# A change to a kernel

A Trainium2 kernel in Tile. Each change is traced through the code before it is run; then its result is given, and at the end why.

## The inputs

From the reference program:

~~~python
D_MODEL = 2048
BATCH = 1
SEQ = 256
DEPTH = 2
MEM_LEN = 256
N_HEADS = 12
MIX_WIDTH = 3 * D_MODEL // 4
HEAD_DIM = MIX_WIDTH // N_HEADS
DIFF_QK_DIM = HEAD_DIM // 2
N_KV_HEADS = 4
GQA_GROUP = N_HEADS // N_KV_HEADS
KV_WIDTH = N_KV_HEADS * HEAD_DIM
WINDOW = 128
BLOCK = 128
N_MEM_HEADS = 4
MEM_WIDTH = D_MODEL - MIX_WIDTH
MEM_HEAD_DIM = MEM_WIDTH // N_MEM_HEADS
D_FF = 4 * D_MODEL
N_BUCKETS = 32
MAX_DISTANCE = 128
RMS_EPS = 1e-6
NEG_INF = -1e30
N_LAYERS_A = (DEPTH + 1) // 2
N_LAYERS_B = DEPTH // 2
IN_A = 3 * MIX_WIDTH + MEM_WIDTH
IN_B = MIX_WIDTH + 2 * KV_WIDTH + MEM_WIDTH
kernel_name = "hybrid_diffattn_swa_sink_memxattn_encoder"
_drawn_inputs = setup_inputs
def setup_inputs(seed: int = 0) -> dict:
    key = jax.random.key(seed)
    ks = jax.random.split(key, 26)
    f32 = jnp.float32
    def w(k, shape, fan_in):
        return jax.random.normal(k, shape, f32) * fan_in ** -0.5
    def gain(k, shape):
        return 1.0 + 0.05 * jax.random.normal(k, shape, f32)
    x = jax.random.normal(ks[0], (BATCH, SEQ, D_MODEL), f32)
    mem = jax.random.normal(ks[1], (BATCH, MEM_LEN, D_MODEL), f32)
    offset = jax.random.randint(ks[2], (BATCH, 1), 0, 1024, dtype=jnp.int32)
    positions = offset + jnp.arange(SEQ, dtype=jnp.int32)[None, :]
    return {
        "x": x,
        "mem": mem,
        "positions": positions,
        "rel_bias": 0.5 * jax.random.normal(ks[3], (N_BUCKETS, N_HEADS), f32),
        "norm_attn": gain(ks[4], (DEPTH, D_MODEL)),
        "norm_mem": gain(ks[5], (DEPTH, D_MODEL)),
        "norm_mlp": gain(ks[6], (DEPTH, D_MODEL)),
        "w_in_a": w(ks[7], (N_LAYERS_A, D_MODEL, IN_A), D_MODEL),
        "a_q_norm": gain(ks[8], (N_LAYERS_A, DIFF_QK_DIM)),
        "a_k_norm": gain(ks[9], (N_LAYERS_A, DIFF_QK_DIM)),
        "a_lambda_q1": 0.1 * jax.random.normal(ks[10], (N_LAYERS_A, DIFF_QK_DIM), f32),
        "a_lambda_k1": 0.1 * jax.random.normal(ks[11], (N_LAYERS_A, DIFF_QK_DIM), f32),
        "a_lambda_q2": 0.1 * jax.random.normal(ks[12], (N_LAYERS_A, DIFF_QK_DIM), f32),
        "a_lambda_k2": 0.1 * jax.random.normal(ks[13], (N_LAYERS_A, DIFF_QK_DIM), f32),
        "a_subln": gain(ks[14], (N_LAYERS_A, HEAD_DIM)),
        "w_in_b": w(ks[15], (N_LAYERS_B, D_MODEL, IN_B), D_MODEL),
        "b_q_norm": gain(ks[16], (N_LAYERS_B, HEAD_DIM)),
        "b_k_norm": gain(ks[17], (N_LAYERS_B, HEAD_DIM)),
        "b_sink": 0.5 * jax.random.normal(ks[18], (N_LAYERS_B, N_HEADS), f32),
        "w_mem_kv": w(ks[19], (DEPTH, D_MODEL, 2 * MEM_WIDTH), D_MODEL),
        "m_q_norm": gain(ks[20], (DEPTH, MEM_HEAD_DIM)),
        "m_k_norm": gain(ks[21], (DEPTH, MEM_HEAD_DIM)),
        "w_out": w(ks[22], (DEPTH, MIX_WIDTH + MEM_WIDTH, D_MODEL), MIX_WIDTH + MEM_WIDTH),
        "w_up": w(ks[23], (DEPTH, D_MODEL, D_FF), D_MODEL),
        "w_down": w(ks[24], (DEPTH, D_FF, D_MODEL), D_FF),
    }
def setup_inputs(seed=0):
    import zlib
    import numpy as np
    out = dict(_drawn_inputs(seed))
    spreads = {}
    factors = {'norm_mem': 8.0,
     'a_lambda_q1': 8.0,
     'b_q_norm': 8.0,
     'b_k_norm': 8.0,
     'b_sink': 8.0,
     'm_q_norm': 8.0,
     'm_k_norm': 8.0,
     'a_lambda_q2': 3.134}
    for name, (base, spread) in spreads.items():
        noise = np.random.default_rng([zlib.crc32(name.encode()), seed]).standard_normal(out[name].shape)
        drawn = base * np.exp(spread * noise) if base else spread * noise
        out[name] = __import__('jax').numpy.asarray(drawn.astype(out[name].dtype))
    for name, factor in factors.items():
        out[name] = (out[name] * factor).astype(out[name].dtype)
    return out
~~~

## The kernel

This version passes the check below. Parts that the changes do not touch are left out, as marked.

~~~python
import math
from collections import deque
from contextlib import ExitStack
import numpy as np
import concourse.bacc as bacc
import concourse.bass as bass
import concourse.tile as tile
from concourse import mybir
from concourse._compat import with_exitstack
from concourse.bass_utils import run_bass_kernel_spmd
from concourse.masks import make_identity
F32 = mybir.dt.float32
# ... lines 13 to 17 left out
AX = mybir.AxisListType
P = 128
S = 256
D = 2048
KT = D // P
FF = 4 * D
EPS = 1e-6
NEG = -1e30
LOWEST = -3.0e38
GAP = 3
# ... lines 28 to 33 stand in the diff
ROWS_AT = 6
PREP_AT = 9
BGAP = 4
SCORED = 4
RES_AT = 8
RES_GAP = 1
SQ_WAIT = 3
# ... lines 41 to 52 stand in the diff
LAM_INIT = 0.8 - 0.6 * math.exp(-0.3 * 0)
G_ATTN, G_MEM, G_MLP = 0, 2 * KT, 4 * KT
G_AQ, G_AK, G_BQ, G_BK = 96, 97, 98, 99
G_MQ, G_MK, G_SUB = 100, 102, 104
NG = 105
R_SINK = 256
R_POS = 268
NR = 524
@with_exitstack
def trunk(ctx: ExitStack, tc: tile.TileContext, xin, xtok, memin, memtok, posrel, gcol, rows,
          w_a, w_b, w_mem, w_out, w_up, w_down, out):
    nc = tc.nc
    cp = ctx.enter_context(tc.tile_pool(name="cp", bufs=1))
    wp = ctx.enter_context(tc.tile_pool(name="wp", bufs=4))
    xp = ctx.enter_context(tc.tile_pool(name="xp", bufs=1))
    tp = ctx.enter_context(tc.tile_pool(name="tp", bufs=1))
    pp = ctx.enter_context(tc.tile_pool(name="pp", bufs=4, space=bass.MemoryType.PSUM))
    dp = ctx.enter_context(tc.tile_pool(name="dp", bufs=1, space=bass.MemoryType.DRAM))
    uid = [0]
    def nm(s):
        uid[0] += 1
        return f"{s}{uid[0]}"
    def bank(tag="aux"):
        return pp.tile([P, 512], F32, tag=tag, name=nm(tag))
    def quad(tag, shape=(P, 2, 2, 256), dt=F32R):
        return xp.tile(list(shape), dt, tag=tag, name=nm(tag), bufs={"x2": 8, "h2": 6, "blk": 10}[tag])
    class Halves:
        def __init__(self, tag_of=lambda pair: "x2"):
            self.tag_of = tag_of
            self.pairs = {}
        def __getitem__(self, k):
            return self.pairs[k // 2][:, k % 2]
        def new(self, k):
            if k // 2 not in self.pairs:
                self.pairs[k // 2] = quad(self.tag_of(k // 2))
            return self[k]
    def blk(shape, dt):
        return quad("blk", shape, dt)
    def big(shape):
        return xp.tile(shape, F32, tag="big", name=nm("big"), bufs=1)
    def t2k(shape, dt=F32):
        return tp.tile(shape, dt, tag="t2k", name=nm("t2k"), bufs=6)
    def t1k():
        return tp.tile([P, 256], F32, tag="t1k", name=nm("t1k"), bufs=4)
    def small(n):
        return tp.tile([P, n], F32, tag="sm", name=nm("sm"), bufs=36)
    def as32(t):
        return t.bitcast(F32)
    gc = cp.tile([P, NG], F32, name="gc")
    nc.scalar.dma_start(gc[:, 0:KT], gcol[:, 0:KT])
    xt = cp.tile([P, 2, D], F32, name="xt")
    nc.scalar.preload_act_table_set("natural_log_exp_and_others")
    ident = cp.tile([P, P], F32, name="ident")
    make_identity(nc, ident)
    ones = cp.tile([P, P], F32, name="ones")
    nc.vector.memset(ones, 1.0)
    warm = bank()
    for _ in range(WARM):
# ... lines 111 to 116 left out
    def inv_sqrt(dst, src, n):
        y = small(n)
        nc.scalar.activation(y, src, AF.Ln)
        nc.scalar.activation(y, y, AF.Exp, scale=-0.5)
        e = small(n)
        nc.vector.tensor_tensor(e, y, y, op=ALU.mult)
        nc.vector.scalar_tensor_tensor(e, e, -0.5, src, op0=ALU.mult, op1=ALU.mult)
        nc.vector.scalar_tensor_tensor(dst, e, 1.5, y, op0=ALU.add, op1=ALU.mult)
# ... lines 125 to 127 left out
    class Stage:
        def __init__(self, f, gap, after=None, light=False):
            self.f = f
            self.gap = gap
# ... lines 132 to 139 left out
    def Light(f, gap):
        return Stage(f, gap, gap, True)
    class Task:
        def __init__(self, stages, after=(), wait=0, gap=GAP, front=False):
            self.stages = deque(stages)
            self.after = list(after)
            self.gap = gap
            self.ready = clock[0] + wait
            tasks.insert(0 if front else len(tasks), self)
        def can(self):
            return all(not t.stages for t in self.after)
        def light(self):
            return getattr(self.stages[0], "light", False)
        def room(self):
            return getattr(self.stages[0], "room", lambda: True)()
        def step(self):
            done = self.stages.popleft()
            done()
            gap = getattr(done, "after", None)
            if gap is None:
                gap = getattr(self.stages[0], "gap", None) if self.stages else None
                gap = self.gap if gap is None else gap
            self.ready = clock[0] + gap
            if not self.stages:
                tasks.remove(self)
    def tick(n=1):
        clock[0] += 1
        for t in [t for t in tasks if t.light()]:
            if t.ready <= clock[0] and t.can():
                t.step()
        for _ in range(n):
            for t in tasks:
                if t.ready <= clock[0] and t.can() and t.room():
                    t.step()
                    break
    def flush(only=None):
        def left():
            return tasks if only is None else [t for t in only if t.stages]
        while left():
            t = left()[0]
            while not t.can():
                t = next(a for a in t.after if a.stages)
            t.step()
    weights = {"a": w_a, "b": w_b, "mem0": w_mem[0], "mem1": w_mem[1], "out0": w_out[0], "out1": w_out[1],
               "up0": w_up[0], "up1": w_up[1], "down0": w_down[0], "down1": w_down[1]}
    plan = deque()
    def plan_chunks(name, chunks):
        plan.extend((name, c, j) for c in chunks for j in range(8))
# ... lines 188 to 203 stand in the diff
    done = [None]
    sums = {}
    slots = deque()
    def raw_quad(name, shape, taken=None):
        if name.startswith("out"):
            return quad("blk", shape, F32)
        taken.append(slots.popleft())
# ... lines 211 to 216 stand in the diff
    def first_sum(a, first, upper):
        nc.vector.tensor_tensor(a, first.rearrange("p (a n) -> p a n", a=2), upper.unsqueeze(1).broadcast_to([P, 2, 512]), op=ALU.add)
    def make_sums(layer):
        name = f"down{layer}"
        def copy(h, j):
            made_in[name, h, j] = dp.tile([P, 2, 512], F32, name=nm("madesum"))
            after_piece(nc.gpsimd.dma_start(made_in[name, h, j].rearrange("p a n -> p (a n)"), weights[name][h, 2 * j]))
        def add(h, j):
            upper = weights[name][h, 2 * j + 1][:, 512:1024]
            nc.gpsimd.dma_start(made_in[name, h, j], upper.unsqueeze(1).broadcast_to([P, 2, 512]), accum_op=ALU.add)
        def after_piece(ins):
            tc.add_manual_dep(ins.ins, done[0].ins.name, mybir.DependencyInfo(mybir.DependencyClass.Sync, mybir.DependencyReason.DATA),
                              reason="behind a piece")
        def step(i):
            if i:
                add(*wanted[i - 1])
            if i < len(wanted):
                copy(*wanted[i])
        wanted = [(h, j) for h in range(2) for j in fast_pairs(name, h)]
        at = fetched[0] + SUM_AT[layer]
        for i in range(len(wanted) + 1):
            making.append((at, lambda i=i: step(i)))
            at += SUM_GAP if at < before_up[layer] else SUM_GAP_UP
    making = deque()
    fetched = [0]
    before_up = [i for i, (name, c, j) in enumerate(plan) if name.startswith("up") and (c, j) == (0, 0)]
    made_in = {}
    hidden_in, hids = {}, {}
    loaded = {}
    def load_pair(name, c, p, early=False):
        key = (name, c, p)
        if key in loaded or p not in fast_pairs(name, c) or early and len(slots) < 4:
            return
        src = weights[name][c]
        taken = []
        first = raw_quad(name, (P, 1024), taken)
        nc.sync.dma_start(first, src[2 * p])
        if key in made_in:
            a = raw_quad(name, (P, 2, 512), taken)
            nc.sync.dma_start(a, made_in[key])
            raw = t2k([P, 512])
            nc.sync.dma_start(raw, src[2 * p + 1][:, 0:512])
        else:
            a = None
            raw = raw_quad(name, (P, 1024), taken)
            nc.sync.dma_start(raw, src[2 * p + 1])
        loaded[key] = first, raw, a, taken
    def sum_pair(name, c, p):
        key = (name, c, p)
        first, raw, a, taken = loaded.pop(key)
# ... lines 267 to 270 left out
        nc.vector.tensor_tensor(b[:, 0, :], a[:, 1, :], first[:, 0:512], op=ALU.add)
        nc.vector.tensor_tensor(b[:, 1, :], b[:, 0, :], raw[:, 0:512], op=ALU.add)
        ah, al, bh, bl = [quad(sums_tag(key), (P, 2, 512)) for _ in range(4)]
        split(ah, al, a)
        split(bh, bl, b)
        sums[key] = (ah, al, bh, bl)
        slots.extend(taken)
    def load_hidden(k):
        if k in hidden_in and k not in hids:
            hids[k] = t2k([P, 512])
            nc.sync.dma_start(hids[k], hidden_in[k])
    def fetch(parts=1, lead=None):
        name, c, j = plan.popleft()
        src = weights[name][c, j]
        p = j // 2
        seven_ = p in fast_pairs(name, c)
        down = name.startswith("down")
        if seven_:
            load_pair(name, c, p)
# ... lines 290 to 300 stand in the diff
        if seven_:
            with tc.issue_after(done[0].ins):
                if j % 2 == 1:
                    split(hi[:, 0:512], lo[:, 0:512], raw[:, 0:512])
                    sum_pair(name, c, p)
                else:
                    split(hi, lo, raw)
        else:
            for i in range(parts):
                s = slice(i * n, (i + 1) * n)
                if lead is not None:
                    lead(i)
                behind[0] = nc.sync.dma_start(raw[:, s], src[:, s])
                done[0] = split(hi[:, s], lo[:, s], raw[:, s])
        ready.append(((name, c, j), hi, lo))
    def piece(name, c, j, lead=None):
        if lead is not None:
            fetch(2, lead)
            if j == 7:
                for _ in range(AHEAD):
                    fetch()
        else:
            while plan and len(ready) <= AHEAD:
                fetch()
        key, hi, lo = ready.popleft()
        assert key == (name, c, j), (key, name, c, j)
        fetched[0] += 1
        while making and making[0][0] <= fetched[0]:
            making.popleft()[1]()
        return hi, lo
    def split_gain(hi, lo, src, g):
        nc.scalar.activation(hi, src, AF.Copy, scale=g)
        nc.vector.scalar_tensor_tensor(lo, src, g, as32(hi), op0=ALU.mult, op1=ALU.subtract)
    def split(hi, lo, src):
        nc.scalar.copy(hi, src)
        return nc.vector.tensor_tensor(lo, src, as32(hi), op=ALU.subtract)
    def make_x2(X2, k, src, g):
        t = X2.new(k)
        split_gain(t[:, 0, :], t[:, 1, :], src, g)
    def chunk_sq(c):
        for t in range(2):
            junk = t2k([P, 512])
            nc.scalar.activation(junk, xt[:, t, c * 512:(c + 1) * 512], AF.Square, accum_out=ssq[:, t, c:c + 1])
    def mean_sq():
        e1 = small(2)
        nc.vector.tensor_reduce(e1, ssq, axis=AX.X, op=ALU.add)
        nc.vector.tensor_scalar(e1, e1, 1.0 / D, EPS, op0=ALU.mult, op1=ALU.add)
# ... lines 348 to 354 left out
    def to_features(c, X2, gain, tag):
        def two(i):
            pt = bank(tag)
            for dd in range(2):
                d = 4 * c + 2 * i + dd
                for t in range(2):
                    nc.tensor.transpose(out=pt[:, dd * S + t * P:dd * S + (t + 1) * P], in_=xt[:, t, d * P:(d + 1) * P], identity=ident)
            for dd in range(2):
                d = 4 * c + 2 * i + dd
                make_x2(X2, d, pt[:, dd * S:(dd + 1) * S], gc[:, gain + d:gain + d + 1])
        return Task([lambda: two(0), lambda: two(1)], wait=1, gap=1)
    def chunk_tok(w, c, X2, before=None, lead=None, steps=1):
        ps = [bank("mm") for _ in range(2)]
        for j in range(8):
            if before is not None:
                before(j)
            hi, lo = piece(w, c, j, lead and (lambda i: lead(2 * j + i)))
            for kk in range(2):
                for t in range(2):
                    k = 2 * j + kk
                    ws = slice(kk * 512, kk * 512 + 512)
                    xh = X2[k][:, 0, t * P:(t + 1) * P]
                    xl = X2[k][:, 1, t * P:(t + 1) * P]
                    nc.tensor.matmul(ps[t], lhsT=xh, rhs=hi[:, ws], start=(k == 0), stop=False)
                    nc.tensor.matmul(ps[t], lhsT=xh, rhs=lo[:, ws], start=False, stop=False)
                    nc.tensor.matmul(ps[t], lhsT=xl, rhs=hi[:, ws], start=False, stop=(k == KT - 1))
            tick(steps)
        return ps
    def chunk_out(w, c, nj, x2_of, tag, steps=1):
        ps = [bank(tag) for _ in range(4)]
        def cols(kk, o):
            return slice(kk * 512 + o * P, kk * 512 + (o + 1) * P)
        def hi_mm(o, k, hi, x2):
            nc.tensor.matmul(ps[o], lhsT=hi[:, cols(k % 2, o)], rhs=x2.rearrange("p a s -> p (a s)"),
                             start=(k == 0), stop=(k == 2 * nj - 1))
        def lo_mm(o, k, lo, x2):
            nc.tensor.matmul(ps[o][:, 256:512], lhsT=lo[:, cols(k % 2, o)], rhs=x2[:, 0, :], start=False, stop=False)
        for j in range(0, nj, 2):
            two = [piece(w, c, j + i) for i in range(2)]
            x2 = [x2_of(2 * j + i) for i in range(4)]
            if j == 0:
                for o in range(4):
                    hi_mm(o, 0, two[0][0], x2[0])
            for kk in range(4):
                for o in range(4):
                    lo_mm(o, 2 * j + kk, two[kk // 2][1], x2[kk])
            for kk in range(1 if j == 0 else 0, 4):
                for o in range(4):
                    hi_mm(o, 2 * j + kk, two[kk // 2][0], x2[kk])
            for _ in range(2):
                tick(steps)
        return ps
# ... lines 407 to 411 left out
    def one_of_eight(own, n, t, k, k_last, two, at):
        three(own[n][t], k == 0, k == k_last, lambda part: at(k % 2, t, part), two[(k + n) % 2], UPPER if n else LOWER)
    def differences(t2, h):
        v = t2k([P, 512])
        h4 = h.rearrange("p (a s) -> p a s", a=4)
        nc.vector.tensor_tensor(v[:, 0:256].rearrange("p (a s) -> p a s", a=2), h4[:, 0:4:3, :],
                                h4[:, 1:2, :].broadcast_to([P, 2, P]), op=ALU.subtract)
        nc.vector.tensor_tensor(v[:, 256:384], h[:, 384:512], v[:, 0:128], op=ALU.add)
        nc.vector.tensor_tensor(v[:, 384:512], h[:, 256:384], v[:, 256:384], op=ALU.subtract)
        split(t2[:, 0, :], t2[:, 1, :], v)
    def seven(own, side, first_, last_, two, sums2, at, t2):
        ah, al, bh, bl = [v.rearrange("p a n -> p (a n)") for v in sums2]
        def d(i):
            return lambda part: t2[:, part, i * P:(i + 1) * P]
        three(side[0], first_, last_, lambda part: at(0, 0, part), two[0], LOWER)
        three(own[0][0], False, False, lambda part: at(1, 0, part), two[1], LOWER)
        three(own[1][0], False, False, d(3), two[0], UPPER)
        three(side[1], first_, last_, d(0), (ah, al), UPPER)
# ... lines 430 to 446 stand in the diff
        hi = blk([P, 4, S], F32R)
        lo = blk([P, 4, S], F32R)
        def rows():
            ms = small(2 * nseg)
            rs = small(2 * nseg)
            for t in range(2):
                sq = t2k([P, 512])
                nc.scalar.activation(sq, ps[t], AF.Square)
                m = ms[:, t * nseg:(t + 1) * nseg]
                nc.vector.tensor_reduce(m, sq.rearrange("p (n d) -> p n d", d=dim), axis=AX.X, op=ALU.add)
                nc.vector.tensor_scalar(m, m, 1.0 / dim, st[:, t:t + 1], op0=ALU.mult, op1=ALU.add)
            inv_sqrt(rs, ms, 2 * nseg)
            for t in range(2):
                q = t2k([P, 512])
                nc.vector.tensor_tensor(q.rearrange("p (n d) -> p n d", d=dim), ps[t].rearrange("p (n d) -> p n d", d=dim),
                                        rs[:, t * nseg:(t + 1) * nseg].unsqueeze(2).broadcast_to([P, nseg, dim]), op=ALU.mult)
                qn.append(q)
        def tr():
            for t in range(2):
                pt = bank()
                for h in range(4):
                    nc.tensor.transpose(out=pt[:, h * P:(h + 1) * P], in_=qn[t][:, h * P:(h + 1) * P], identity=ident)
                ts = slice(t * P, (t + 1) * P)
                split_gain(hi[:, :, ts], lo[:, :, ts], pt.rearrange("p (h s) -> p h s", s=P), g)
        if not later:
            rows()
        return (hi, lo), Task([rows, tr][not later:], wait=WAIT, gap=WAIT)
# ... lines 474 to 476 left out
    def val_split(ps, st):
        hi = blk([P, 2, 512], F32R)
        lo = blk([P, 2, 512], F32R)
# ... lines 480 to 482 left out
    def transpose_p(p_of):
        pt = bank()
        for kt in range(2):
            for qt in range(2):
                nc.tensor.transpose(out=pt[:, kt * S + qt * P:kt * S + (qt + 1) * P], in_=p_of(qt)[:, kt * P:(kt + 1) * P], identity=ident)
        return pt
    def diff_head(hl, qT, kT, v, bias, H2, hg):
        box = {}
        def scores():
# ... lines 492 to 496 left out
            ps = [bank(), bank()]
# ... lines 498 to 504 left out
            for qt in range(2):
                s = t2k([P, 2, S])
                for c in range(2):
                    i = c * 2 + qt
                    nc.vector.tensor_tensor_reduce(s[:, c, :], ps[c][:, qt * S:(qt + 1) * S], bias[:, hg, qt, :], 1.0, LOWEST,
                                                   ALU.add, ALU.max, m[:, i:i + 1])
                    nc.vector.tensor_scalar_mul(nm_[:, i:i + 1], m[:, i:i + 1], -1.0)
                    nc.scalar.activation(s[:, c, :], s[:, c, :], AF.Exp, bias=nm_[:, i:i + 1], scale=1.0, accum_out=sm[:, i:i + 1])
                box["s"].append(s)
            box["sm"] = sm
        def weigh():
# ... lines 516 to 519 left out
            nc.vector.scalar_tensor_tensor(rho, sm[:, 0:2], neglam[:, 0:1], rec, op0=ALU.mult, op1=ALU.mult)
# ... lines 521 to 523 left out
        def values():
            scored[0] -= 1
            pt = transpose_p(lambda qt: box["s"][qt][:, 0, :])
# ... lines 527 to 551 left out
        def finish():
            pt = bank()
            for qt in range(2):
                nc.tensor.transpose(out=pt[:, qt * P:(qt + 1) * P], in_=box["on"][:, qt * P:(qt + 1) * P], identity=ident)
            make_x2(H2, hg, pt[:, 0:S], gs[:, 4:5])
        return Scores(scores), Light(weigh, 3), values, mix, finish
    def plain_head(hl, kl, qT, kT, v, bias, sink, H2, hg):
        box = {}
        def scores():
# ... lines 561 to 570 left out
            if bias is not None:
# ... lines 572 to 576 left out
                src = s
            else:
                src = ps.rearrange("p (a k) -> p a k", k=S)
# ... lines 580 to 591 left out
        def values():
            pt = transpose_p(lambda qt: box["s"][:, qt, :])
# ... lines 594 to 640 left out
    def bias_table():
        tab = tabs["pr"][:, 2:50]
        parts = []
        for i in range(3):
            part = cp.tile([P, 48], BF16, name=f"tab{i}")
# ... lines 646 to 687 left out
    def scalars():
        lv = rw[:, 0:256].rearrange("p (a b d) -> p a b d", a=2, b=2)
        pr = t1k()[:, 0:128].rearrange("p (a d) -> p a d", a=2)
        nc.vector.tensor_tensor(pr, lv[:, :, 0, :], lv[:, :, 1, :], op=ALU.mult)
        lm = small(2)
        nc.vector.tensor_reduce(lm, pr, axis=AX.X, op=ALU.add)
# ... lines 694 to 702 left out
    def mem_stats():
        msq = small(4)
        def load(i, box):
            box.append(quad("h2", (P, 1024), F32))
            with tc.issue_after(behind[0].ins):
                nc.sync.dma_start(box[0], memtok[:, i * 1024:(i + 1) * 1024])
        def square(i, box):
            nc.scalar.activation(box[0], box[0], AF.Square, accum_out=msq[:, i:i + 1])
        def means():
            e1 = small(2)
            nc.vector.tensor_reduce(e1, msq.rearrange("p (t a) -> p t a", a=2), axis=AX.X, op=ALU.add)
            nc.vector.tensor_scalar(e1, e1, 1.0 / D, EPS, op0=ALU.mult, op1=ALU.add)
# ... lines 715 to 717 left out
        for i in range(4):
            box = []
            parts.append(Task([Light(lambda i=i, box=box: load(i, box), 0), Light(lambda i=i, box=box: square(i, box), MEM_GAP)],
                              parts[-1:], wait=MEM_AT, gap=0))
        Task([Light(means, 0)], parts)
    def mem_part(layer, qm, qd, H2):
        M2 = Halves()
        box = {}
        def before(j):
            if j % 2 == 0:
                raw = quad("h2", (P, 4, S), F32)
                nc.sync.dma_start(raw, memin[:, 512 * j:512 * j + 1024].rearrange("p (k s) -> p k s", s=S))
                box["raw"] = raw
            for k in (2 * j, 2 * j + 1):
                src = box["raw"][:, k % 4, :]
                make_x2(M2, k, src, gc[:, G_MEM + layer * KT + k:G_MEM + layer * KT + k + 1])
        ps = chunk_tok(f"mem{layer}", 0, M2, before)
        kT, kd = norm_T(ps, mst, 4, gc[:, G_MK + layer:G_MK + layer + 1], layer == 0)
        vbox = [None, None]
        heads = [plain_head(h, h, qm, kT, vbox, None, None, H2, 12 + h) for h in range(4)]
        firsts = [Task(h[:1], (qd, kd)) for h in heads]
        ps = chunk_tok(f"mem{layer}", 1, M2)
        flush([kd])
        vbox[0], vbox[1] = val_split(ps, mst)
        for i, h in enumerate(heads):
            done_heads[12 + i] = Task(h[1:], [firsts[i]])
    done_heads = {}
    def out_proj(layer, H2):
        X2 = Halves()
        diffs = {}
        for half_ in range(2):
            tag, other = ("mm", "aux") if half_ == 0 else ("aux", "mm")
            own = [[bank(tag) for _ in range(2)] for _ in range(2)]
            fast = fast_pairs(f"out{layer}", half_)
            def add_to(n, t, src):
                c = 2 * half_ + n
                d = xt[:, t, c * 512:(c + 1) * 512]
                nc.vector.tensor_tensor(d, src, d, op=ALU.add)
            for j in range(8):
                flush([done_heads[2 * j], done_heads[2 * j + 1]])
                if j == fast[0]:
                    flush()
                    side = [bank(other) for _ in range(4)]
                two = [piece(f"out{layer}", half_, 2 * j + i) for i in range(2)]
                pair = H2.pairs[j]
                def at(kk, t, part):
# ... lines 764 to 774 stand in the diff
                    for kk in range(2):
                        for t in range(2):
                            for n in range(2):
                                one_of_eight(own, n, t, 2 * j + kk, KT - 1, two, at)
                else:
                    for n in range(2):
                        for t in range(2):
                            for kk in range(2):
                                one_of_eight(own, n, t, 2 * j + kk, KT - 1, two, at)
                if j == fast[-1]:
                    shared(side, add_to)
                for _ in range(2):
                    tick(2)
            for n in range(2):
                for t in range(2):
                    add_to(n, t, own[n][t])
                chunk_sq(2 * half_ + n)
                to_features(2 * half_ + n, X2, G_MLP + layer * KT, tag)
        return X2
    def mlp(layer, X2, last):
        hT = []
# ... lines 796 to 802 stand in the diff
        def keep(j):
            t2 = quad("h2", (P, 2, 512))
# ... lines 805 to 828 stand in the diff
        def h2_of(j):
# ... lines 830 to 836 stand in the diff
            chunks = (2 * half_, 2 * half_ + 1)
            fast = fast_pairs(f"down{layer}", half_)
            plain_last = max(j for j in range(fast[-1]) if j not in fast)
            def add_to(n, t, src, i=0):
                at = chunks[n] * 512 + i
                d = xt[:, t, at:at + src.shape[1]]
                nc.vector.scalar_tensor_tensor(d, src, r2[:, t:t + 1], d, op0=ALU.mult, op1=ALU.add)
                return at, d
            def finish(n, t, src, i=0):
                at, d = add_to(n, t, src, i)
                if last:
                    nc.sync.dma_start(out[:, t * D + at:t * D + at + src.shape[1]], d)
            def by_columns(n, t):
                for i in (0, 256):
                    part_ = bank("mm")[:, 0:256]
                    for j, two, at in held:
                        for kk in range(2):
                            three(part_, j == held[0][0] and kk == 0, j == held[-1][0] and kk == 1,
                                  lambda part: at(kk, t, part), two[(kk + n) % 2], slice(n * 512 + i, n * 512 + i + 256))
                    finish(n, t, part_, i)
            held = []
            for j in range(32):
                if j == fast[0]:
                    side = [bank("aux" if half_ == 0 else "mm") for _ in range(4)]
                two = [piece(f"down{layer}", half_, 2 * j + i) for i in range(2)]
                at = h2_of(j)
                if last and half_ == 1 and j >= 30:
                    held.append((j, two, at))
                    continue
                if j in fast:
                    t2 = quad("h2", (P, 2, 512))
                    nc.gpsimd.dma_start(t2, kept[j])
                    seven(ps, side, j == fast[0], j == fast[-1], two, sums.pop((f"down{layer}", half_, j)), at, t2)
                else:
                    for kk in range(2):
                        for t in range(2):
                            for n in range(2):
                                own_last = 2 * plain_last + 1 if last and half_ == 1 and n == t == 1 else 4 * KT - 1
                                one_of_eight(ps, n, t, 2 * j + kk, own_last, two, at)
                if j == fast[-1]:
# ... lines 877 to 884 stand in the diff
                        by_columns(n, t)
                        continue
                    for j, two, at in held:
                        for kk in range(2):
                            one_of_eight(ps, n, t, 2 * j + kk, 4 * KT - 1, two, at)
                    finish(n, t, ps[n][t])
# ... lines 891 to 896 stand in the diff
    xs = {}
    def load_x(k, n):
        if k % 4 == 0:
            xs[k // 4] = xp.tile([P, 4, S], F32, tag="h2", name=nm("xs"), bufs=6)
        nc.sync.dma_start(xs[k // 4][:, k % 4:k % 4 + n, :], xin[:, S * k:S * (k + n)].rearrange("p (k s) -> p k s", s=S))
    def load_residual(c):
        cs = slice(c * 512, (c + 1) * 512)
        with tc.issue_after(behind[0].ins):
            nc.sync.dma_start(xt[:, :, cs], xtok.rearrange("p (t d) -> p t d", t=2)[:, :, cs])
    def first(k):
        if k < SINGLE:
            load_x(k, 1)
        elif k % 2 == 0:
            load_x(k, 2)
        make_x2(X2, k, xs[k // 4][:, k % 4, :], gc[:, G_ATTN + k:G_ATTN + k + 1])
    bias = big([P, 12, 2, S])
    prep = Task([Light(load_rows, 0), Light(bias_distance, 0), Light(bias_float, PREP_AT - ROWS_AT)]
                + [Light(f, 1) for f in (bias_size, scalars, lambda: bias_steps(12, 16), lambda: bias_steps(23, 32),
                                         lambda: bias_steps(46, 64, 91), bias_side, bias_table)], wait=ROWS_AT, gap=1)
    rows_done = [Task([lambda i=i: bias_hot(i), lambda i=i: bias_rows(i, bias)], [prep], wait=BW, gap=BGAP) for i in range(8)]
    Task([lambda: bias_save(bias)], rows_done)
    H2 = Halves(lambda pair: "h2" if pair < 6 else "x2")
    make_sums(0)
    loads = Task([lambda c=c: load_residual(c) for c in range(4)], wait=RES_AT, gap=RES_GAP, front=True)
    for g in range(3):
        if g == 2:
            mem_stats()
        ps = chunk_tok("a", 6 + g, X2, lead=first if g == 0 else None)
        steps = 2 if g == 0 else 1
        v = blk([P, 2, 512], F32)
        if g == 0:
            for t in range(2):
                nc.scalar.copy(v[:, t, :], ps[t])
# ... lines 930 to 932 left out
            Task([lambda c=c: chunk_sq(c) for c in range(4)] + [start_stats], wait=SQ_WAIT, gap=1, front=True)
        else:
            val_f32(v, ps, st0)
        ps = chunk_tok("a", g, X2, steps=steps)
        qT, qd = norm_T(ps, st0, 8, gs[:, 0:1])
        ps = chunk_tok("a", 3 + g, X2)
        kT, kd = norm_T(ps, st0, 8, gc[:, G_AK:G_AK + 1])
        for h in range(4):
            done_heads[4 * g + h] = Task(diff_head(h, qT, kT, v, bias, H2, 4 * g + h), [qd, kd] + rows_done)
    ps = chunk_tok("a", 9, X2)
    qm, qd = norm_T(ps, st0, 4, gs[:, 2:3])
    mem_part(0, qm, qd, H2)
    X2 = out_proj(0, H2)
    X2 = mlp(0, X2, False)
    st1 = cp.tile([P, 4], F32, name="st1")
    H2 = Halves(lambda pair: "h2" if pair < 6 else "x2")
    bias = bias_load()
    make_sums(1)
    ps = chunk_tok("b", 3, X2, steps=2)
    row_stats(st1)
    kT, kd = norm_T(ps, st1, 4, gc[:, G_BK:G_BK + 1])
    ps = chunk_tok("b", 4, X2)
    vv = val_split(ps, st1)
    for g in range(3):
        ps = chunk_tok("b", g, X2)
        qT, qd = norm_T(ps, st1, 4, gs[:, 1:2])
        for h in range(4):
            n = 4 * g + h
            done_heads[n] = Task(plain_head(h, n // 3, qT, kT, vv, bias, rw[:, R_SINK + n:R_SINK + n + 1], H2, n), [qd, kd])
    ps = chunk_tok("b", 5, X2)
    qm, qd = norm_T(ps, st1, 4, gs[:, 3:4])
    mem_part(1, qm, qd, H2)
    X2 = out_proj(1, H2)
    mlp(1, X2, True)
    flush()
def _pieces(w):
    n, k, m = w.shape
    return np.ascontiguousarray(
        w.reshape(n, k // 256, 2, P, m // 512, 512).transpose(0, 4, 1, 3, 2, 5)).reshape(n, m // 512, k // 256, P, 1024)
def _pairs(w):
    n, k, m = w.shape
    b = w.reshape(n, k // 256, 2, P, m // 1024, 2, 512).transpose(0, 4, 1, 2, 5, 3, 6)
    a = np.stack([np.concatenate([b[:, :, :, 0, 0], b[:, :, :, 1, 1]], axis=-1),
                  np.concatenate([b[:, :, :, 1, 0], b[:, :, :, 0, 1]], axis=-1)], axis=3)
    return np.ascontiguousarray(a).reshape(n, m // 1024, k // 128, P, 1024)
# ... lines 978 to 982 left out
def _feature_major(x):
    return np.ascontiguousarray(x.reshape(S, KT, P).transpose(2, 1, 0)).reshape(P, KT * S)
def kernel(**inputs):
    a = {k: np.asarray(v) for k, v in inputs.items()}
    two = lambda v: np.concatenate([v, v], axis=1).T
    gcol = np.concatenate(
        [_cols(a["norm_attn"]), _cols(a["norm_mem"]), _cols(a["norm_mlp"]), two(a["a_q_norm"]), two(a["a_k_norm"]),
# ... lines 990 to 994 left out
    rows = np.concatenate([a["a_lambda_q1"], a["a_lambda_k1"], a["a_lambda_q2"], a["a_lambda_k2"], a["b_sink"], pos.reshape(1, S).view(np.float32)], axis=1)
    arrays = {
        "xin": _feature_major(a["x"][0]),
        "xtok": _token_major(a["x"][0]),
        "memin": _feature_major(a["mem"][0]),
        "memtok": _token_major(a["mem"][0]),
        "posrel": np.concatenate([pos.reshape(2, P).T.copy().view(np.float32), rel], axis=1),
        "gcol": gcol,
        "rows": rows,
        "w_a": _pieces(a["w_in_a"])[0],
# ... lines 1005 to 1011 stand in the diff
    feed, args = {}, []
    for name, v in arrays.items():
        v = np.ascontiguousarray(v)
        feed[f"in_{name}"] = v
        args.append(nc.dram_tensor(f"in_{name}", v.shape, mybir.dt.from_np(v.dtype), kind="ExternalInput").ap())
    out = nc.dram_tensor("out", (P, 2 * D), F32, kind="ExternalOutput").ap()
    with tile.TileContext(nc) as tc:
        trunk(tc, *args, out)
    r = run_bass_kernel_spmd(nc, [feed], core_ids=[0])
    y = np.asarray(r.results[0]["out"]).reshape(P, 2, D)
    return np.ascontiguousarray(y.transpose(1, 0, 2)).reshape(1, S, D)
~~~

## The check

Each version is built for the chip and then run in the instruction-level simulator with its race detector on. The run must end, and the outputs must be finite and agree with the reference within bounds. A version can fail by a data race, a semaphore race, a deadlock, NaN or inf, wrong values, a read of memory that it has not written, or a refusal by the build. The simulator fills memory that was never written with NaN and refuses most reads of bytes that still belong to an earlier tile. Tile gives a tile its slot at its first write; tiles of one tag take their slots in the order in which the code first writes them, while other ready work may be reordered; a deadlock over slots is found when the kernel is built.

## Change 1, to the kernel above

~~~diff
--- before.py
+++ after.py
@@ -28,6 +28,7 @@
 DIFF_AT = {5: 4, 4: 6}
 BW = 14
 OUT_FAST = ((5,), (4, 5))
+UP_FAST = (2, 4, 6)
 WAIT = 2
 MEM_AT = 3
 MEM_GAP = 3
@@ -41,12 +42,12 @@
 SINGLE = 4
 AHEAD = 2
 WARM = 10
-FAST = (1, 3, 5, 7, 9, 10, 12, 14, 16, 18, 19, 21, 23, 25, 27, 29)
-LATE = (3, 5, 7, 9, 11, 13, 15, 17, 19, 21, 23, 25, 27)
-AWAY = range(6, 12)
-LATE_BLK = (9, 13, 17, 21, 25)
+FAST = (2, 4, 6, 8, 10, 11, 13, 15, 16, 18, 20, 21, 23, 25, 27, 29)
+LATE = (2, 4, 6, 8, 10, 13, 15, 18, 20, 23, 25, 27, 29)
+AWAY = range(6, 14)
+LATE_BLK = (10, 15, 20, 25, 29)
 LOOK = 2
-KEEP_AFTER = (2, 6)
+KEEP_AFTER = (2, 5, 8, 11)
 SUM_AT = {0: 26, 1: 2}
 SUM_GAP = 5
 SUM_GAP_UP = 10
@@ -188,16 +189,18 @@
     def fast_pairs(name, h):
         if name.startswith("out"):
             return OUT_FAST[h]
+        if name.startswith("up"):
+            return UP_FAST
         if name.startswith("down"):
             return LATE if (name, h) == ("down0", 1) else FAST
         return ()
-    def plan_pairs(name, n):
-        plan.extend((name, h, j) for h in range(2) for j in range(2 * n))
+    def plan_pairs(name, n, halves=2):
+        plan.extend((name, h, j) for h in range(halves) for j in range(2 * n))
     for layer, (name, chunks) in enumerate((("a", (6, 0, 3, 7, 1, 4, 8, 2, 5, 9)), ("b", (3, 4, 0, 1, 2, 5)))):
         plan_chunks(name, chunks)
         plan_chunks(f"mem{layer}", range(2))
         plan_pairs(f"out{layer}", 8)
-        plan_chunks(f"up{layer}", range(16))
+        plan_pairs(f"up{layer}", 8, 8)
         plan_pairs(f"down{layer}", 32)
     ready = deque()
     behind = [None]
@@ -211,6 +214,8 @@
         t = taken[-1].rearrange("p k s -> p (k s)")
         return t.rearrange("p (a n) -> p a n", a=2) if len(shape) == 3 else t
     def sums_tag(key):
+        if key[0].startswith("up"):
+            return "h2"
         if key[0] == "down0" and key[1] == 1:
             return "blk" if key[2] in LATE_BLK else "x2"
         return "blk" if key[0].startswith("out") else "x2"
@@ -290,11 +295,13 @@
             raw = loaded[name, c, p][j % 2]
         else:
             raw = wp.tile([P, 1024], F32, tag="raw", name=nm("raw"))
-        if down and j % 2 == 0:
-            load_hidden(p)
+        if name.startswith(("up", "down")) and j % 2 == 0:
+            if down:
+                load_hidden(p)
             for i in range(1, LOOK + 1):
                 load_pair(name, c, p + i, True)
-            load_hidden(p + 1)
+            if down:
+                load_hidden(p + 1)
         hi = wp.tile([P, 1024], F32R, tag="hi", name=nm("hi"))
         lo = wp.tile([P, 1024], F32R, tag="lo", name=nm("lo"))
         n = 1024 // parts
@@ -430,17 +437,23 @@
         three(side[3], first_, last_, d(1), (ah, al), LOWER)
         three(side[2], first_, last_, d(2), (bh, bl), LOWER)
         three(own[0][1], False, False, lambda part: at(1, 1, part), (bh, bl), UPPER)
-    def shared(side, add_to):
+    def side_sums(side):
         q1, u2, u3, u4, u5 = [t2k([P, 512]) for _ in range(5)]
         nc.scalar.copy(q1, side[0])
         nc.vector.tensor_tensor(u2, side[2], q1, op=ALU.subtract)
         nc.vector.tensor_tensor(u4, side[1], u2, op=ALU.subtract)
         nc.vector.tensor_tensor(u3, u2, side[3], op=ALU.subtract)
         nc.vector.tensor_tensor(u5, u3, side[1], op=ALU.subtract)
-        add_to(0, 0, q1)
-        add_to(0, 1, u4)
-        add_to(1, 0, u3)
-        add_to(1, 1, u5)
+        return (q1, u4), (u3, u5)
+    def shared(side, add_to):
+        for n, of in enumerate(side_sums(side)):
+            for t, u in enumerate(of):
+                add_to(n, t, u)
+    def pair_differences(pair, t2):
+        src = as32(pair)
+        h = t2k([P, 512])
+        nc.vector.tensor_tensor(h.rearrange("p (k s) -> p k s", k=2), src[:, :, 0, :], src[:, :, 1, :], op=ALU.add)
+        differences(t2, h)
     def norm_T(ps, st, nseg, g, later=False):
         dim = 512 // nseg
         qn = []
@@ -764,11 +777,8 @@
                     return pair[:, kk, part, t * P:(t + 1) * P]
                 for i in [i for i, when in DIFF_AT.items() if half_ == 0 and when == j]:
                     flush([done_heads[2 * i], done_heads[2 * i + 1]])
-                    src = as32(H2.pairs[i])
-                    h = t2k([P, 512])
-                    nc.vector.tensor_tensor(h.rearrange("p (k s) -> p k s", k=2), src[:, :, 0, :], src[:, :, 1, :], op=ALU.add)
                     diffs[i] = blk([P, 2, 512], F32R)
-                    differences(diffs[i], h)
+                    pair_differences(H2.pairs[i], diffs[i])
                 if j in fast:
                     seven(own, side, j == fast[0], j == fast[-1], two, sums.pop((f"out{layer}", half_, j)), at, diffs[j])
                 elif j < 7:
@@ -796,7 +806,7 @@
         kept = {}
         wide = big([P, 6, 4, S])
         slots.clear()
-        slots.extend(wide[:, c - 6] for c in AWAY)
+        slots.extend(wide[:, i] for i in range(4))
         hidden_in.clear()
         def hidden(j):
             return hT[j // 2].rearrange("p k s -> p (k s)")[:, (j % 2) * 512:(j % 2) * 512 + 512]
@@ -805,24 +815,63 @@
             differences(t2, hidden(j))
             kept[j] = dp.tile([P, 2, 512], F32R, name=nm("kept"))
             nc.gpsimd.dma_start(kept[j], t2)
-        for c in range(16):
-            ps = chunk_out(f"up{layer}", c, 8, lambda k: X2[k], "mm" if c % 2 == 0 else "aux", 2 if c == 0 else 1)
-            if c == 0:
+        name = f"up{layer}"
+        diffs = {}
+        def own_add(own, u):
+            for n in range(2):
+                for t in range(2):
+                    nc.vector.tensor_tensor(u[n][t], own[n][t], u[n][t], op=ALU.add)
+        def to_hidden(q, n, u, i, tag):
+            c = 2 * q + n
+            if i == 0:
+                hT.append(wide[:, c - 10] if c >= 14 else blk([P, 4, S], F32))
+            pt = bank(tag)
+            for oo in range(2):
+                for t in range(2):
+                    o = 2 * i + oo
+                    nc.tensor.transpose(out=pt[:, oo * S + t * P:oo * S + (t + 1) * P], in_=u[n][t][:, o * P:(o + 1) * P], identity=ident)
+            j = 2 * c + i
+            nc.scalar.activation(hidden(j), pt, AF.Relu)
+            nc.scalar.activation(hidden(j), hidden(j), AF.Square)
+            if c in AWAY:
+                hidden_in[j] = dp.tile([P, 512], F32, name=nm("hid"))
+                nc.gpsimd.dma_start(hidden_in[j], hidden(j))
+            if any(j in fast_pairs(f"down{layer}", h) for h in range(2)):
+                Task([Light(lambda: keep(j), 0)], wait=KEEP_AFTER[2 * n + i])
+        for q in range(8):
+            tag, other = ("mm", "aux") if q % 2 == 0 else ("aux", "mm")
+            own = [[bank(tag) for _ in range(2)] for _ in range(2)]
+            for j in range(8):
+                if j == UP_FAST[0]:
+                    side = [bank(other) for _ in range(4)]
+                if q == 0 and j + 1 in UP_FAST:
+                    diffs[j + 1] = quad("h2" if j + 1 == UP_FAST[0] else "blk", (P, 2, 512))
+                    pair_differences(X2.pairs[j + 1], diffs[j + 1])
+                two = [piece(name, q, 2 * j + i) for i in range(2)]
+                pair = X2.pairs[j]
+                def at(kk, t, part):
+                    return pair[:, kk, part, t * P:(t + 1) * P]
+                if j in UP_FAST:
+                    seven(own, side, j == UP_FAST[0], j == UP_FAST[-1], two, sums.pop((name, q, j)), at, diffs[j])
+                elif j < 7:
+                    for kk in range(2):
+                        for t in range(2):
+                            for n in range(2):
+                                one_of_eight(own, n, t, 2 * j + kk, KT - 1, two, at)
+                else:
+                    for n in range(2):
+                        for t in range(2):
+                            for kk in range(2):
+                                one_of_eight(own, n, t, 2 * j + kk, KT - 1, two, at)
+                if j == UP_FAST[-1]:
+                    u = side_sums(side)
+                for _ in range(2):
+                    tick(2)
+            own_add(own, u)
+            if q == 0:
                 mlp_stats()
-            ht = wide[:, c - 6] if 6 <= c < 12 else blk([P, 4, S], F32)
-            for o in range(4):
-                t = t1k()
-                nc.scalar.copy(t, ps[o][:, 256:512])
-                nc.vector.tensor_tensor(t, ps[o][:, 0:256], t, op=ALU.add)
-                nc.vector.scalar_tensor_tensor(ht[:, o, :], t, 0.0, t, op0=ALU.max, op1=ALU.mult)
-            hT.append(ht)
-            if c in AWAY:
-                for i in range(2):
-                    hidden_in[2 * c + i] = dp.tile([P, 512], F32, name=nm("hid"))
-                    nc.gpsimd.dma_start(hidden_in[2 * c + i], hidden(2 * c + i))
-            for j in (2 * c, 2 * c + 1):
-                if any(j in fast_pairs(f"down{layer}", h) for h in range(2)):
-                    Task([Light(lambda j=j: keep(j), 0)], wait=KEEP_AFTER[j % 2])
+            Task([lambda q=q, u=u, n=n, i=i, tag=tag: to_hidden(q, n, u, i, tag) for n in range(2) for i in range(2)], wait=1, gap=0)
+        slots.extend(blk([P, 4, S], F32) for _ in range(2))
         N2 = Halves()
         while making:
             making.popleft()[1]()
@@ -830,7 +879,6 @@
             t2 = quad("h2", (P, 2, 512))
             split(t2[:, 0, :], t2[:, 1, :], hids.pop(j) if j in hidden_in else hidden(j))
             return lambda kk, t, part: t2[:, part, kk * S + t * P:kk * S + (t + 1) * P]
-        flush()
         for half_ in range(2):
             tag = "mm" if half_ == 0 else "aux"
             ps = [[bank(tag) for _ in range(2)] for _ in range(2)]
@@ -877,8 +925,8 @@
                     shared(side, add_to)
                     if last and half_ == 1:
                         add_to(1, 1, ps[1][1])
-                tick()
-                tick()
+                for _ in range(2):
+                    tick(2)
             for n in range(2):
                 for t in range(2):
                     if held and n == t == 1:
@@ -891,6 +939,7 @@
                 if not last:
                     chunk_sq(chunks[n])
                     to_features(chunks[n], N2, G_ATTN + KT, tag)
+        slots.clear()
         return N2
     X2 = Halves()
     st0 = cp.tile([P, 4], F32, name="st0")
@@ -1005,7 +1054,7 @@
         "w_b": _pieces(a["w_in_b"])[0],
         "w_mem": _pieces(a["w_mem_kv"]),
         "w_out": _pairs(a["w_out"]),
-        "w_up": _pieces(a["w_up"]),
+        "w_up": _pairs(a["w_up"]),
         "w_down": _pairs(a["w_down"]),
     }
     nc = bacc.Bacc("TRN2", target_bir_lowering=False, num_devices=1)
~~~

### Trace

1. Hunks, in the diff's order.
   - Constants: `UP_FAST = (2, 4, 6)`; new `FAST`, `LATE`, `LATE_BLK`; `AWAY = range(6, 14)`; four `KEEP_AFTER` waits.
   - `fast_pairs`/plan: up becomes 8 column halves of 16 pieces.
   - `sums_tag`: up sums take tag `h2` (6 slots).
   - `fetch`: early `load_pair` for up as well.
   - `side_sums`, `shared`, `pair_differences`: refactors, with five `t2k`.
   - `out_proj`: calls the helper.
   - `mlp`: slots become `wide[:, 0..3]` plus two `blk`. Up runs in `seven`/`one_of_eight` form, token-major, with a transposing `to_hidden` (banks `mm`/`aux`). `flush()` goes.
   - Down: `tick(2)`; `slots.clear()` at the end.
   - `w_up` uses `_pairs`.

2. Layout. `_pairs` on (2, 2048, 8192) gives (2, 8, 16, 128, 1024). The plan asks for c in 0..7 and j in 0..15: 128 pieces, as 16 x 8 gave before. `before_up` still finds (0, 0). The indices match.

3. Are the slots ready for up loads? Out's last `piece` fetches up pieces 0 and 1 before `mlp` fills `slots`. In fetch j=0 the call `load_pair(name, c, 2, True)` meets `early and len(slots) < 4`. Layer 0 starts with an empty deque, and layer 1 is emptied by the new `slots.clear()`, so it returns. At j=2 (p=1) `slots` holds four and pair 2 loads, leaving two. At j=4 pair 4 is refused as early; at j=5 `sum_pair` leaves four again, and at j=6 pair 4 loads. The forced load never pops an empty deque. At q=7 the down prefetch takes pair 2 from the same four.

4. Does `h2` hold? `diffs[2]` holds one for all of up. Sums hold four: pair 2's are written in `piece` 3 (j=1, which fetches piece 5), read at j=2; pair 4's come at j=3. Since 2, 4, 6 are not adjacent, sets do not overlap. `keep` takes one. 1 + 4 + 1 = 6 of 6, and `diffs[2]` is written before the first sums. H2's quads were last read in out. Lines 267 to 270, which make `a` and `b`, are left out and are not guessed at.

5. Does `blk` hold? Chunks 0..5 keep six, `diffs[4]` and `diffs[6]` two, and AWAY chunks rotate through two: ten of ten. Chunk 8 is first written at q=5 j=0. Chunk 6 (written at q=4 j=0) has its store there and `keep(13)` within about 7 ticks of q=4's 16. Chunk 7's last wait of 11 lands near tick 13, before q=5. Chunks 14 and 15 use `wide[:, 4]` and `wide[:, 5]`, disjoint from slots 0..3. The two `blk` slots are first written in down, after the diffs' last read at q=7 j=6. In down0 half 1, sums for pair 10 need four: by j=9 chunks 0..3 are finished, so 2 + 2 + 4 = 8.

6. PSUM. q=0: `own` is `mm`, `side` is `aux`. `side` is evacuated at j=6 by `side_sums`, and q=1's `own` then takes `aux`. `to_hidden` of q=0 takes `mm` banks after `own_add`. Could it fall after `side` of q=1 starts at j=2? With wait=1, gap=0 and `tick(2)`, two steps run per tick, so all four are done in j=0. For q=7 the tag is `aux`; down half 0 uses `mm` for `ps` and takes `aux` at j=2, after the steps of j=0. The accumulation flags open at k=0 and close at k=15 (pair 7), neither being fast. Each bank carries one group, so the zero region rule in the Trainium skill's PSUM page is kept.

7. Are the X2 pairs there when up reads them? `pair_differences(X2.pairs[2])` at j=1 uses out's half 0 features, made long before. Pair 4 at j=3 comes from the last `to_features` tasks: two tasks of two steps, wait=1, gap=1. Tick 1 runs both `two(0)`, tick 2 both `two(1)`, all within j=0. No KeyError.

8. `t2k` (six). `side_sums` makes five; q1, u3, u4, u5 stay until the transposes in the next j=0. `keep`'s v adds one, and a prefetched down pair's `raw` at q=7 one more: six. At down fetch p=20, hidden tiles 19, 20, 21 live, with raws of 20 and 21: five. The third early pair is refused, because two loaded pairs leave two of six slots. At j=29 `side_sums` needs five, and the loaded hidden pairs end at 27.

9. Arithmetic. `side_sums` returns (q1, u4), (u3, u5), the same n, t positions as the removed `add_to` calls. `own_add` adds own PSUM on VectorE with one PSUM input, legal. `to_hidden` puts block `2 * i + oo`, token tile t at `oo * S + t * P`, which is how `h2_of` reads it. Relu then Square equals max(t,0)·t. ScalarE reads PSUM and writes SBUF, legal. `j` is local to `to_hidden`, and the lambda binds q, u, n, i, tag.

10. What did the removed `flush()` guarantee? hT 14 and 15 are written in down's j=0 ticks and read from j=28. `keep(29)` is emitted about 5 ticks later, before j=29. Chunk 13's `keep(27)` lands inside q=7. `hidden_in[26..27]` is written at q=7 j=0 and loaded around down j=24. All are in place.

11. Down's `x2`. Adjacent FAST pairs (10, 11), (15, 16) and (20, 21) need two sets, 8 of 8. In down0 half 0 N2 is not yet there; half 1 uses LATE, which has no adjacent pair, so 4 for N2 and 4 for sums. N2's four pairs are written in the ticks of j=0, before sums at j=1. `plain_last` is 28 and `fast[-1]` 29, as the held columns expect. `made_in` copies are followed by their adds well before up ends, and `while making` drains the rest.

12. Every opened suspicion closes on printed lines. The riskiest new access is the up sums in `h2`, exactly six of six; it closes on the spacing of `UP_FAST` and the early `diffs[2]`. What remains is the unprinted part of `sum_pair`. The forecast is that the version passes.

Verdict before the run: it passes the check (chance of passing: 77 in 100).

### Result

The version passed the check. It also gave the right result on a Trainium2 chip.

## Why change 1 passed

A near version deadlocked:

~~~text
DeadlockException: Deadlock detected!
Tile big2289_10748 (needed by I-10749, InstDMACopy from kernel.py::691) is waiting for a slot of tag 'big' of pool 'xp' (bufs=1); all of that tag's slots are held by big978_4683.
Tile mm2546_11903 (needed by I-11911, InstMatmult from kernel.py::385) is waiting for a slot of tag 'mm' of pool 'pp' (bufs=4); all of that tag's slots are held by mm2408_11325, mm2409_11326, mm2478_11610, mm2479_11611.
Tile hi2560_11963 (needed by I-11966, InstTensorCopy from kernel.py::342) is waiting for a slot of tag 'hi' of pool 'wp' (bufs=4); all of that tag's slots are held by hi2521_11813, hi2527_11840, hi2549_11906, hi2555_11933.
[cut]
~~~

From that version to this one:

~~~diff
--- before.py
+++ after.py
@@ -817,5 +817,4 @@
             nc.gpsimd.dma_start(kept[j], t2)
         name = f"up{layer}"
-        apart = [wide[:, 4], wide[:, 5]]
         diffs = {}
         def own_add(own, u):
@@ -826,5 +825,5 @@
             c = 2 * q + n
             if i == 0:
-                hT.append(blk([P, 4, S], F32))
+                hT.append(wide[:, c - 10] if c >= 14 else blk([P, 4, S], F32))
             pt = bank(tag)
             for oo in range(2):
@@ -847,5 +846,5 @@
                     side = [bank(other) for _ in range(4)]
                 if q == 0 and j + 1 in UP_FAST:
-                    diffs[j + 1] = apart.pop().rearrange("p k s -> p (k s)").rearrange("p (a n) -> p a n", a=2).bitcast(F32R) if apart else quad("h2", (P, 2, 512))
+                    diffs[j + 1] = quad("h2" if j + 1 == UP_FAST[0] else "blk", (P, 2, 512))
                     pair_differences(X2.pairs[j + 1], diffs[j + 1])
                 two = [piece(name, q, 2 * j + i) for i in range(2)]
@@ -873,5 +872,5 @@
                 mlp_stats()
             Task([lambda q=q, u=u, n=n, i=i, tag=tag: to_hidden(q, n, u, i, tag) for n in range(2) for i in range(2)], wait=1, gap=0)
-        slots.extend(wide[:, i] for i in (4, 5))
+        slots.extend(blk([P, 4, S], F32) for _ in range(2))
         N2 = Halves()
         while making:
@@ -941,4 +940,5 @@
                     chunk_sq(chunks[n])
                     to_features(chunks[n], N2, G_ATTN + KT, tag)
+        slots.clear()
         return N2
     X2 = Halves()
~~~

The place most likely to break is the leftover `slots` deque at the end of layer 0's `mlp`. It holds views of that layer's `wide`, a tile of tag `big` with one slot.

Change 1 lets `fetch` call `load_pair(name, c, p + i, True)` for up pieces too. Up pieces 0 and 1 of layer 1 are fetched from out's last pieces, before the new `mlp` runs its own `slots.clear()`. At piece 0, p=0 and `LOOK = 2` ask for pair 2, which is in `UP_FAST`. The new `slots.clear()` before `return N2` leaves the deque empty, so `early and len(slots) < 4` returns.

The near version lacks that line. Its six stale views pass the test, and the load writes into layer 0's `wide`. That tile cannot be released before this access, yet layer 1's bias takes the same tag earlier. The message names the two `big` tiles: big2289_10748, written by a DMA, waits for big978_4683. Likely these are the `bias_load` tile and layer 0's `wide`. The mm and hi waits most likely follow behind it.

The rule, one slot freed only after its last access, comes from the message and the code. The kernel before the change was protected by `if down and j % 2 == 0`.

The trace in hindsight. The forecast was right, and step 3 decided it: it quotes the early load and the new `slots.clear()`, though it does not follow what stale views would do to `big`. Its second sentence is loose: with `AHEAD = 2` each `piece` call fetches one piece there, so out's last two calls fetch up pieces 0 and 1, one each. Step 8 is false where it says "The third early pair is refused": at p=20 the window is 20 to 22, and only 20 and 21 are in `FAST`, so no third pair is asked for. The other recounts hold, among them h2 at 6, blk at 10 and 8, and x2 at 8. Step 12 names the h2 sums as riskiest, whereas the near run points at `slots`. Steps 4 and 12 leave open lines 267 to 270; the result settles that these pass.

To carry over. When a prefetch is extended to a new phase, check that the list of buffer views it draws from was emptied before the views' single-slot tile is replaced by a later tile of the same tag.
